# A change to a kernel

A Trainium2 kernel in raw Bass. Each change is traced through the code before it is run; then its result is given, and at the end why.

## The inputs

From the reference program:

~~~python
D_MODEL = 1024
BATCH = 1
SEQ = 512
DEPTH = 2
N_A_LAYERS = DEPTH // 2
N_B_LAYERS = DEPTH - N_A_LAYERS
D_FF = 4 * D_MODEL
NORM_EPS = 1e-6
NEG = -1e30
DIFF_HEAD_DIM = 64
DIFF_HEADS = D_MODEL // (2 * DIFF_HEAD_DIM)
Q_BLOCK = 128
REL_BUCKETS = 32
REL_MAX_DIST = 128
REL_HEADS = 2 * DIFF_HEADS
NSA_HEAD_DIM = 64
NSA_HEADS = D_MODEL // NSA_HEAD_DIM
NSA_KV_HEADS = 4
NSA_GROUP = NSA_HEADS // NSA_KV_HEADS
CMP_LEN = 32
CMP_STRIDE = 16
CMP_HIDDEN = 256
SLC_LEN = 64
SLC_TOPK = 16
SLC_FORCED_LOCAL = 2
FORCE_BONUS = 1e4
WINDOW = 512
NSA_Q_BLOCK = 32
NSA_IN_COLS = NSA_HEADS * NSA_HEAD_DIM + 3 * NSA_HEADS
KV_COLS = 6 * NSA_KV_HEADS * NSA_HEAD_DIM
DEPTH_2 = 1
D_MIX = D_MODEL
SSD_WIDTH = D_MIX // 2
SSD_HEAD_DIM = 64
SSD_HEADS = SSD_WIDTH // SSD_HEAD_DIM
SSD_GROUPS = 2
SSD_STATE = 128
SSD_CONV = 4
SSD_CHUNK = 128
ATTN_WIDTH = D_MIX // 4
ATTN_HEAD_DIM = 64
ATTN_HEADS = ATTN_WIDTH // ATTN_HEAD_DIM
ATTN_BLOCK = 128
CONV_KERNEL = 31
N_EXPERT_GROUPS = 4
def setup_inputs(seed=0):
    out = dict(first_inputs(seed))
    for name, value in second_inputs(seed + 1).items():
        if name != "x":
            out[name + "_2"] = value
    return out
def setup_inputs(seed=0):
    import zlib
    import numpy as np
    out = dict(_drawn_inputs(seed))
    spreads = {}
    factors = {'attn_norm': 4.241,
     'a_subln': 5.806,
     'kv_ada_b': 6.801,
     'kv_norm': 8.0,
     'cmp_pos': 4.323,
     'norm_mix_g_2': 5.763,
     'ssd_conv_b_2': 6.833,
     'ssd_d_2': 64.0,
     'ssd_norm_g_2': 8.0,
     'fox_f_bias_2': 48.872,
     'fox_norm_g_2': 8.0,
     'cm_conv_b_2': 8.0,
     'cm_ln_g_2': 8.0,
     'cm_ln_b_2': 8.0,
     'norm_ffn_g_2': 5.463,
     'b_router_group_2': 8.0,
     'b_router_expert_2': 8.0,
     'final_norm_g_2': 8.287}
    for name, (base, spread) in spreads.items():
        noise = np.random.default_rng([zlib.crc32(name.encode()), seed]).standard_normal(out[name].shape)
        drawn = base * np.exp(spread * noise) if base else spread * noise
        out[name] = __import__('jax').numpy.asarray(drawn.astype(out[name].dtype))
    for name, factor in factors.items():
        out[name] = (out[name] * factor).astype(out[name].dtype)
    return out
~~~

## The kernel

This version passes the check below. Parts that the changes do not touch are left out, as marked.

~~~python
import math
from contextlib import ExitStack
import numpy as np
import concourse.bass as bass
from concourse import mybir
F32 = mybir.dt.float32
I32 = mybir.dt.int32
U32 = mybir.dt.uint32
ACT = mybir.ActivationFunctionType
ALU = mybir.AluOpType
AX = mybir.AxisListType
P = 128
T = 512
NT = T // P
D = 1024
KT = D // P
CH = 4096
# ... lines 18 to 25 left out
NSA_G, NSA_R = 4, 4
N_CMP = 31
SSD_HEADS = 8
EXPERTS, EGROUPS, EPG = 32, 4, 8
D_EXP = 512
OVER = 9
# ... lines 32 to 38 stand in the diff
DIFF = 2 * DIFF_HEADS + 2
STREAM = {}
def stream_plan():
    at = 0
    for name, n in (("ada_a", ADA_A0), ("diff", DIFF), ("out_a", 2), ("mlp1_a", 16), ("mlp2_a", 16),
                    ("cmp", 3), ("nsa", 4 * NSA_G), ("out_b", 2), ("mlp1_b", 16), ("mlp2_b", 16),
# ... lines 45 to 64 left out
N_VEC = vec_plan()
CON = {}
def con_plan():
    at = 0
    for name, n in (("ident", 128), ("tri_ones", 512), ("neg_upper_t", 128), ("neg_future", 128),
                    ("bucket", 512), ("cmp_neg", 128), ("cmp_ok", 128), ("tri_strict", 128),
                    ("prio4", 4), ("prio32", 32), ("lt32", 32), ("blk", OVER), ("tie", 32), ("tie_rows", 1), ("row", 1), ("iota", 128), ("flip", 128),
                    ("edge", BLOCKS + OVER + 1), ("token", 8), ("choice", 8)):
        CON[name] = (at, n)
# ... lines 74 to 76 left out
class Chain:
    def __init__(self, eng, sem, base=0):
        self.eng, self.sem, self.base, self.n = eng, sem, base, 0
    def link(self, ins):
        self.n += 1
        ins.then_inc(self.sem, 1)
        self.eng.wait_ge(self.sem, self.base + self.n)
    def round(self, it, per_round, start=0):
        self.base, self.n = start + it * per_round, 0
# ... lines 86 to 104 left out
def con(m, name, rows=P):
# ... lines 106 to 138 left out
    return dve.scalar_tensor_tensor(w, w, 1.0, row, ALU.mult, ALU.mult, accum_out=out)
# ... lines 140 to 146 left out
def phase_start(nc, m):
    at, n = STREAM["ada_a"]
    with Phase(nc) as ph:
        sem = ph.sem
        small, consts, xin, sig, chn, cond_in, cond_ok, mod_done, bias_mm, bias_sb, lamc, sqd, paired, summed, rooted, inverse = (
            sem(s) for s in ("small", "consts", "xin", "sig", "chn", "cond_in", "cond_ok", "mod_done",
# ... lines 153 to 157 left out
        with nc.Block(no_gpsimd_drain=True) as block:
            @block.sync
            def _(sp):
                sp.dma_start(m.vec[:], m.d_vec).then_inc(small, 16)
                sp.dma_start(m.con[:], m.d_con).then_inc(consts, 16)
                sp.dma_start(m.xT[:], m.d_x.rearrange("(k p) t -> p k t", p=P)).then_inc(xin, 16)
# ... lines 164 to 166 left out
            def _(act):
                act.wait_ge(small, 16)
                act.activation(sg, m.vec[:, 0:16], ACT.Exp, scale=-1.0).then_inc(sig, 1)
# ... lines 170 to 172 left out
                act.activation(crow.rearrange("p (b n) -> p b n", b=2), m.ps[:, 1:3, :], ACT.Copy).then_inc(cond_ok, 1)
                act.wait_ge(xin, 16)
                for k in range(KT):
                    act.activation(m.hT[:, k, :], m.xT[:, k, :], ACT.Square).then_inc(sqd, 1)
# ... lines 177 to 186 left out
            def _(dve):
# ... lines 188 to 197 left out
                dve.tensor_tensor(m.cact[:], m.vec[:, 0:16], sg, ALU.mult).then_inc(sig, 1)
# ... lines 199 to 208 left out
                for k in range(0, KT, 2):
                    dve.wait_ge(sqd, k + 2)
                    dve.tensor_tensor(m.hT[:, k, :], m.hT[:, k, :], m.hT[:, k + 1, :], ALU.add).then_inc(paired, 1)
# ... lines 212 to 253 left out
    return dve.tensor_tensor(out.rearrange("p (i q) -> p i q", i=NT), con(m, "ident")[:, None, :].to_broadcast([P, NT, P]),
                             st[:, :, None].to_broadcast([P, NT, P]), ALU.mult)
# ... lines 256 to 285 left out
        ins = pe.matmul(out[:, i * P:(i + 1) * P], st[:, i:i + 1].to_broadcast([P, P]), con(m, "ident"),
                        start=True, stop=True)
    return ins
def keep_busy(m, pe, bank, n):
    for _ in range(n):
        pe.matmul(m.ps[:, bank, 0:P], con(m, "ident"), con(m, "ident"), start=True, stop=True)
def scale_rows(m, dve, outs, scaled, tiles=range(KT)):
    for j, (_, out) in enumerate(outs):
# ... lines 294 to 307 left out
    order = [("head", 0), ("mod", 2), ("mod", 3), ("head", 1)]
# ... lines 309 to 312 left out
def phase_diff(nc, m):
    at, _ = STREAM["diff"]
    b = m.big
    take = lambda o, n: b[:, o:o + n]
# ... lines 317 to 323 left out
    oT = m.oT
# ... lines 325 to 333 left out
    ident, flip = con(m, "ident"), con(m, "flip")
# ... lines 335 to 337 left out
    with Phase(nc) as ph:
# ... lines 339 to 349 left out
        with nc.Block(no_gpsimd_drain=True) as block:
# ... lines 351 to 364 left out
            def _(pe):
# ... lines 366 to 449 left out
                for h in range(heads):
                    more = h + 1 < heads
# ... lines 452 to 469 left out
            def _(act):
# ... lines 471 to 474 left out
                def v_evac(h):
# ... lines 476 to 478 left out
                    act.activation(vs, m.ps[:, 4, :], ACT.Copy).then_inc(v_sb, 1)
                def vt_evac(h):
# ... lines 481 to 483 left out
                    act.activation(vt[:, h % 2, :], m.ps[:, 2, :], ACT.Copy).then_inc(v_tok, 1)
# ... lines 485 to 490 left out
                def output(h):
                    act.wait_ge(pv, h + 1)
                    act.activation(oT[:, h, :], m.ps[:, 4, :], ACT.Copy).then_inc(o_sb, 1)
# ... lines 494 to 500 left out
                for h in range(heads):
                    more = h + 1 < heads
# ... lines 503 to 596 left out
def phase_residual(nc, m, name, actT, gate, gains, parts=(), silu=()):
# ... lines 598 to 622 left out
    with Phase(nc) as ph:
# ... lines 624 to 630 left out
        with nc.Block(no_gpsimd_drain=True) as block:
# ... lines 632 to 638 left out
            def _(pe):
# ... lines 640 to 647 left out
                def product(name, p, a, b, k0=None):
                    for k in range(4):
                        if k0 is not None:
                            ready(k0 + k)
                        ins = pe.matmul(out_of(name, p), a[:, k, :], b[:, k, :], start=(k == 0), stop=(k == 3))
                    ins.then_inc(prod, 1)
# ... lines 654 to 709 left out
            def _(act):
                for j, k in enumerate(silu):
                    act.wait_ge(normed, k + 1)
                    act.activation(actT[:, k, :], actT[:, k, :], ACT.Silu, bias=fl(m, "cm_ln_b")[:, j:j + 1]).then_inc(active, 1)
                act.activation(m.rs[:, 0:1], m.eps2[:], ACT.Sqrt)
                for h in range(2):
                    act.wait_ge(prod, order_of("P1", 2 * h + 1))
                    act.activation(p1_all[:, 2 * H * h:2 * H * (h + 1)], m.ps[:, 2 * h, :], ACT.Copy).then_inc(p1_ok, 1)
# ... lines 718 to 725 left out
                act.activation(m.st[:, 0:NT], m.ps[:, 0, 0:NT], ACT.Sqrt, bias=m.eps[:, 0:1], scale=1.0 / D).then_inc(rooted, 1)
# ... lines 727 to 800 left out
def phase_mlp(nc, m, name1, name2, shift, gate, cvec, mod_out, mod_bias, width, gains, inner=None):
    hid = m.big[:, :].rearrange("p (f t) -> p f t", f=32)
# ... lines 803 to 846 left out
    order = [4 * half + j for half in range(2) for j in (2, 3, 0, 1)]
# ... lines 848 to 864 left out
    with Phase(nc) as ph:
# ... lines 866 to 872 left out
        added, mod2_done, chn2, sqd, freed, sqd2, freed2, summed, whole, rooted, inverse = (
            sem(s) for s in ("added", "mod2_done", "chn2", "sqd", "freed", "sqd2",
                             "freed2", "summed", "whole", "rooted", "inverse"))
# ... lines 876 to 880 left out
        with nc.Block(no_gpsimd_drain=True) as block:
            @block.gpsimd
            def _(pool):
                if not fills:
                    return
                pool.memset(m.zero[:], 0.0).then_inc(zeroed, 1)
                pool.wait_ge(zeroed, 1)
                for h in range(2):
                    pool.dma_start(m.d_yt[:, h * T:(h + 1) * T].rearrange("(b p) n -> p b n", p=P),
                                   m.zero[:, None, :].to_broadcast([P, 2 * NT, T])).then_inc(m.zfill, 16)
# ... lines 891 to 895 left out
            def _(pe):
                def product(i, name, a, b, k0=None):
                    for k in range(4):
                        if k0 is not None:
                            pe.wait_ge(h_ok, k0 + k + 1)
                        ins = pe.matmul(place(i, name), a[:, k, :], b[:, k, :], start=(k == 0), stop=(k == 3))
                    ins.then_inc(prod, 1)
# ... lines 903 to 1024 left out
            def _(act):
# ... lines 1026 to 1032 left out
                act.activation(crow.rearrange("p (b n) -> p b n", b=2), m.ps[:, 5:7, :], ACT.Copy).then_inc(cond_ok, 1)
                for i, (c, q) in enumerate(pairs):
# ... lines 1035 to 1038 left out
                    act.activation(p1, place(i, "P1"), ACT.Copy).then_inc(p1_ok, 1)
# ... lines 1040 to 1047 left out
                for half in range(2):
# ... lines 1049 to 1051 left out
                    act.activation(v1, m.ps[:, bank["P1"], :], ACT.Copy).then_inc(v1_ok, 1)
# ... lines 1053 to 1059 left out
                if inner is None:
                    act.wait_ge(summed, 4)
                    act.activation(m.st[:, 0:NT], sums_at[:, 0, :], ACT.Sqrt, bias=m.eps[:, 0:1], scale=1.0 / D).then_inc(rooted, 1)
                else:
                    act.wait_ge(whole, 1)
                    act.activation(m.st[:, 0:NT], m.st[:, 0:NT], ACT.Sqrt, bias=m.eps2[:], scale=1.0 / D).then_inc(rooted, 1)
# ... lines 1066 to 1068 left out
            def _(dve):
# ... lines 1070 to 1094 left out
                for i, (c, q) in enumerate(pairs):
# ... lines 1096 to 1106 left out
                    dve.tensor_tensor(hid[:, g, H:T], u3, ps("P5"), ALU.add).then_inc(c22, 1)
# ... lines 1108 to 1110 left out
                    dve.tensor_tensor(hid[:, f, 0:H], p1, ps("P2"), ALU.add).then_inc(c11, 1)
                    ada(c, 2 * q, 2 * q + 1)
                    dve.wait_ge(prod, position(i, "P4"))
                    dve.tensor_tensor(hid[:, g, 0:H], u3, ps("P4"), ALU.add).then_inc(c21, 1)
                    dve.wait_ge(prod, position(i, "P3"))
                    dve.wait_ge(u4_ok, i + 1)
                    dve.tensor_tensor(hid[:, f, H:T], u4, ps("P3"), ALU.add).then_inc(c12, 1)
# ... lines 1118 to 1230 left out
def phase_cmp(nc, m):
    at, _ = STREAM["cmp"]
# ... lines 1233 to 1236 left out
    hid = b[:, 12288:12800].rearrange("p (s h g n) -> p s h g n", s=2, h=2, g=NSA_G)
    hkv = m.hkv
    with Phase(nc) as ph:
# ... lines 1240 to 1250 left out
        with nc.Block(no_gpsimd_drain=True) as block:
# ... lines 1252 to 1260 left out
            def _(pe):
# ... lines 1262 to 1294 left out
                pe.matmul(m.ps[:, 7, 0:192], con(m, "flip"), m.tmp[:, 0:192], start=True, stop=True).then_inc(gl, 1)
# ... lines 1296 to 1308 left out
            def _(act):
# ... lines 1310 to 1312 left out
                act.activation(m.tmp[:, 0:192], m.ps[:, 4, 0:192], ACT.Sigmoid).then_inc(act1, 1)
# ... lines 1314 to 1340 left out
def phase_nsa(nc, m):
    at, _ = STREAM["nsa"]
    b = m.big
    take = lambda o, n: b[:, o:o + n]
# ... lines 1345 to 1360 left out
    ident, flip = con(m, "ident"), con(m, "flip")
# ... lines 1362 to 1373 left out
    with Phase(nc) as ph:
# ... lines 1375 to 1382 left out
        with nc.Block(no_gpsimd_drain=True) as block:
# ... lines 1384 to 1401 left out
            def _(pe):
# ... lines 1403 to 1509 left out
                for n in range(units):
                    g, v = n // 4, n % 4
                    ahead, more = n + 1 < units, g + 1 < NSA_G
# ... lines 1513 to 1529 left out
            def _(act):
                def evac(g, v):
# ... lines 1532 to 1537 left out
                    else:
                        if j == 2 and g:
                            act.wait_ge(vtr, g)
                        act.activation(vT[64 * (j - 2):64 * (j - 2) + 64, :], m.ps[64:128, spot(g, v), :], ACT.Copy).then_inc(v_sb, 1)
                def v_evac(g):
                    act.wait_ge(vtr, g + 1)
                    act.activation(vt[:, g % 2, :, :], m.ps[:, 7, :].rearrange("p (k n) -> p k n", k=NT),
                                   ACT.Copy).then_inc(v_tok, 1)
# ... lines 1546 to 1557 left out
                for n in range(units):
                    g, v = n // 4, n % 4
                    ahead, more = n + 1 < units, g + 1 < NSA_G
# ... lines 1561 to 1569 left out
                    for c in range(3):
# ... lines 1571 to 1573 left out
                        act.activation(aT[:, 0, koff[c]:koff[c] + width[c]], m.ps[:, landing(c, 0), 0:width[c]],
                                       ACT.Copy).then_inc(tr_a, 1)
                    if v == 1:
# ... lines 1577 to 1579 left out
                        act.activation(pcT, m.ps[:, 4, :], ACT.Copy).then_inc(pct_sb, 1)
                    if v % 2 == 1:
                        p2 = v // 2
                        act.wait_ge(omm, 2 * g + p2 + 1)
                        act.activation(m.oT[:, 2 * g + p2, :], m.ps[:, 6, :], ACT.Copy).then_inc(o_sb, 1)
            @block.vector
            def _(dve):
# ... lines 1587 to 1640 left out
                for n in range(units):
                    g, v = n // 4, n % 4
                    ahead, more = n + 1 < units, g + 1 < NSA_G
# ... lines 1644 to 1672 left out
def phase_mix(nc, m):
    at, _ = STREAM["mix"]
# ... lines 1675 to 1712 left out
    ident, tri = con(m, "ident"), con(m, "tri_ones")[:, 0:P]
# ... lines 1714 to 1724 left out
    with Phase(nc) as ph:
# ... lines 1726 to 1740 left out
        with nc.Block(no_gpsimd_drain=True) as block:
# ... lines 1742 to 1749 left out
            def _(pe):
# ... lines 1751 to 1792 left out
                def b_rows(n):
                    g, c = steps[n]
                    pe.wait_ge(xd, n + 1)
                    pe.transpose(m.ps[:, 4, 0:P], xbc[:, 4 + g, c * P:(c + 1) * P], ident).then_inc(bt, 1)
# ... lines 1797 to 1948 left out
            def _(act):
                def raw_row(j):
                    act.wait_ge(tile_in, 5 + j)
                    act.activation(raw[:, j, 3:515], m.ps[:, tile_bank(4 + j), :], ACT.Copy).then_inc(ev_a, 1)
                def silu_row(j):
                    act.wait_ge(conv, j + 1)
                    act.activation(xbc[:, j, :], xbc[:, j, :], ACT.Silu, bias=fl(m, "ssd_conv_b")[:, j:j + 1]).then_inc(sig, 1)
                def query_key(n):
                    act.wait_ge(tile_in, n + 1)
                    out = (kk if n % 2 else q)[:, (n - 12) // 2, :]
                    act.activation(out, m.ps[:, tile_bank(n), :], ACT.Copy, scale=1.0 if n % 2 else SCALE).then_inc(ev_a, 1)
                def decays(n):
# ... lines 1961 to 1971 left out
                    act.activation(btok[:, n % 2, :], m.ps[:, 4, 0:P], ACT.Copy).then_inc(btc, 1)
                def key_row(h, bank):
                    act.wait_ge(nbs, h + 1)
                    act.activation(nb[h], m.ps[:, bank, :], ACT.Copy).then_inc(nbc, 1)
# ... lines 1976 to 1987 left out
                def copies(n):
                    for c in range(3):
# ... lines 1990 to 1992 left out
                        act.activation(aT[0][:, koff[c]:koff[c] + width[c]], m.ps[:, landing(c, 0), 0:width[c]],
                                       ACT.Copy).then_inc(tr_a, 1)
                def pair(n, j):
                    act.activation(sqa[n], m.oT[:, j, :], ACT.Square).then_inc(sqd, 1)
                    if n:
                        act.wait_ge(paired, n)
                    act.activation(sqb, m.oT[:, j + 1, :], ACT.Square).then_inc(sqd, 1)
# ... lines 2000 to 2005 left out
                act.activation(v[:, :, :], m.ps[:, 2:6, 0:256], ACT.Copy).then_inc(vread, 1)
# ... lines 2007 to 2048 left out
                act.activation(m.oT[:, 4, :], m.ps[:, 1, :], ACT.Copy).then_inc(o_sb, 1)
# ... lines 2050 to 2056 left out
                act.activation(sq4[0], m.oT[:, 4, :], ACT.Square).then_inc(sqd, 1)
                act.wait_ge(pv, 2)
                act.activation(sq4[1], m.ps[:, 1, :], ACT.Square).then_inc(sqd, 1)
                act.activation(m.oT[:, 5, :], m.ps[:, 1, :], ACT.Copy).then_inc(o_sb, 1)
# ... lines 2061 to 2063 left out
            def _(dve):
# ... lines 2065 to 2090 left out
                def masked(n):
# ... lines 2092 to 2099 left out
                    dve.tensor_tensor(hn(dm[:, n % 2, :]), hn(dm[:, n % 2, :]),
                                      con(m, "neg_upper_t")[:, None, :].to_broadcast([P, 4, P]), ALU.add).then_inc(msk, 1)
# ... lines 2102 to 2117 left out
                def z_gate(j):
# ... lines 2119 to 2121 left out
                    dve.scalar_tensor_tensor(m.oT[:, j, :], m.oT[:, j, :], 0.5, zt[:, j % 2, :], ALU.mult, ALU.mult).then_inc(zo, 1)
# ... lines 2123 to 2202 left out
                for n in range(8):
# ... lines 2204 to 2223 left out
                    else:
                        dve.wait_ge(yd, n + 1)
                        for j in range(2):
                            dve.scalar_tensor_tensor(m.oT[:, 2 * g + j, :], xbc[:, 2 * g + j, :], fl(m, "ssd_d")[:, 2 * g + j:2 * g + j + 1],
# ... lines 2228 to 2234 left out
                for j in range(2):
                    dve.tensor_tensor(m.oT[:, 6 + j, :], cv[:, j, :], mean, ALU.subtract).then_inc(cent, 1)
# ... lines 2237 to 2251 left out
def load_order():
# ... lines 2253 to 2256 left out
    for t in range(BLOCKS):
        if t + 1 < BLOCKS - 1:
            stages += [("g", t + 1), ("u", t + 1)]
        elif t + 1 == BLOCKS:
# ... lines 2261 to 2263 left out
    pinned = [x for x in loads if x[2] < PINNED]
    return places, pinned + [x for x in loads if x[2] >= PINNED]
def ranks_of(place):
    return [place] if place < FULL else [2 * place - FULL, 2 * place - FULL + 1]
# ... lines 2268 to 2274 stand in the diff
    if rank >= PINNED:
        e = sp.value_load(m.order[0:1, rank:rank + 1], min_val=0, max_val=EXPERTS - 1)
    w = {"g": m.d_gate, "u": m.d_up, "d": m.d_down}[kind]
    sp.dma_start(weight_buffers(m)[i % WBUF], w[bass.ds(e, 1), :, :].rearrange("o p n -> p (o n)")
                 ).then_inc(m.wfull[i % WBUF], 16)
def expert_rows(m):
    return m.big[:, 14336:16384].rearrange("p (s n) -> p s n", s=2)
def phase_route(nc, m):
    rows = m.big[:, 8192:12288].rearrange("p (i n) -> p i n", i=NT)
    s = m.tmp
    at = [0]
# ... lines 2286 to 2291 stand in the diff
    ge = take(NT * EGROUPS).rearrange("p (i n) -> p i n", i=NT)
    hot = [take(NT * EXPERTS).rearrange("p (i n) -> p i n", i=NT) for _ in range(2)]
    both = take(NT * EXPERTS).rearrange("p (i n) -> p i n", i=NT)
# ... lines 2295 to 2307 stand in the diff
    row_of = m.big[:, 12288:13312].rearrange("p (n r) -> p n r", n=2 * NT)
    step = m.big[:, 13824:13824 + 8 * (PL + 1)].rearrange("p (n b) -> p n b", n=2 * NT)
    in_block = m.big[:, 14080:14080 + 8 * PL].rearrange("p (n b) -> p n b", n=2 * NT)
    table = m.big[:, 15360:15360 + 24 * PL].rearrange("p (n v b) -> p n v b", n=2 * NT, v=3)
    block_of = take(2 * NT)
    xt0 = expert_rows(m)[:, 0, :]
    bufs = weight_buffers(m)
    ident = con(m, "ident")
    bc = lambda a, n: a[:, :, None].to_broadcast([P, NT, n])
    ibc = lambda a, n: a[:, None, :].to_broadcast([P, NT, n])
    with Phase(nc) as ph:
        sem = ph.sem
        tr, ev, logit, chn, eg, expd, marked, counted, base_in, prefix, slotted, ordered, hs, h_ok = (
            sem(x) for x in ("tr", "ev", "logit", "chn", "eg", "expd", "marked", "counted", "base_in", "prefix",
                             "slotted", "ordered", "hs", "h_ok"))
        picked, compared, ranked, placed, xpick, xa, zeroed = (sem(x) for x in (
            "picked", "compared", "ranked", "placed", "xpick", "xa", "zeroed"))
        gate_in, gate_ok, tables, tabled = (sem(x) for x in ("gate_in", "gate_ok", "tables", "tabled"))
        outs = [(m.mod2[:, 24:32], m.hT)]
        with nc.Block(no_gpsimd_drain=True) as block:
            @block.tensor
            def _(pe):
                wr = fl(m, "w_route").rearrange("p (k n) -> p k n", k=KT)
                for k in range(KT):
                    gated = pe.matmul(m.ps[:, 4 + k // 4, (k % 4) * P:(k % 4 + 1) * P],
                                      m.mod2[:, 40 + k:41 + k].to_broadcast([P, P]), ident, start=True, stop=True)
                gated.then_inc(gate_in, 1)
                for k in range(KT):
                    pe.wait_ge(h_ok, k + 1)
                    for i in range(NT):
                        last = pe.matmul(m.ps[:, i, 0:36], m.hT[:, k, i * P:(i + 1) * P], wr[:, k, :],
                                         start=(k == 0), stop=(k == KT - 1))
                last.then_inc(logit, 1)
                for i in range(NT):
# ... lines 2342 to 2345 left out
                    for k in range(KT):
                        last = pe.transpose(m.ps[:, 4 + 2 * (i % 2) + k // 4, (k % 4) * P:(k % 4 + 1) * P],
                                            m.hT[:, k, i * P:(i + 1) * P], ident)
# ... lines 2349 to 2364 left out
                for k in range(KT):
# ... lines 2366 to 2372 left out
                    if k % 4 == 3:
                        last.then_inc(xpick, 1)
# ... lines 2375 to 2388 left out
            def _(act):
                shift_rows(act, outs, hs, h_ok)
                act.wait_ge(gate_in, 1)
                act.activation(gate_rows(m).rearrange("p (b n) -> p b n", b=2), m.ps[:, 4:6, :], ACT.Copy).then_inc(gate_ok, 1)
                act.wait_ge(eg, 1)
                act.activation(ge, ge, ACT.Exp).then_inc(expd, 1)
                for i in range(NT):
                    act.wait_ge(tr, i + 1)
                    act.activation(rows[:, i, :].rearrange("p (b n) -> p b n", b=2), m.ps[:, 4 + 2 * (i % 2):6 + 2 * (i % 2), :],
                                   ACT.Copy).then_inc(ev, 1)
                    act.wait_ge(ev, i + 1)
                    act.dma_start(m.d_xt[i * P:(i + 1) * P, :], rows[:, i, :]).then_inc(m.written, 16)
                act.wait_ge(eg, 2)
                act.activation(sc[:, 4, :], sc[:, 4, :], ACT.Exp).then_inc(expd, 1)
                for h in range(2):
                    act.wait_ge(xpick, h + 1)
                    act.activation(xt0[:, 512 * h:512 * h + 512], m.ps[:, 4 + h, :], ACT.Copy).then_inc(xa, 1)
            @block.vector
            def _(dve):
# ... lines 2408 to 2456 left out
                dve.tensor_scalar(less[0:EXPERTS, :], key[0:EXPERTS, :], key_rows[0:EXPERTS, 0:1], None, ALU.is_lt).then_inc(compared, 1)
# ... lines 2458 to 2463 left out
                for i in range(NT):
                    dve.tensor_scalar(pick[:, i, :], con(m, "iota"), first[:, i:i + 1], None, ALU.is_equal).then_inc(picked, 1)
# ... lines 2466 to 2479 left out
                c1.link(dve.tensor_scalar(base, rank, float(P // 2), float(FULL * P // 2), ALU.mult, ALU.add))
                c1.link(dve.scalar_tensor_tensor(base, rank, float(P), base, ALU.mult, ALU.min))
                c1.link(dve.tensor_tensor(sl2, sl, ibc(cap, EXPERTS), ALU.is_ge))
                c1.link(dve.tensor_tensor(sl, sl, ibc(base, EXPERTS), ALU.add))
                c1.link(dve.tensor_tensor(jump, cap, base, ALU.add))
                dve.wait_ge(prefix, 1)
                c1.link(dve.tensor_copy(start, m.ps[:, 6, 0:EXPERTS]))
                c1.link(dve.tensor_tensor(incl, start, over, ALU.add))
                c1.link(dve.tensor_scalar(start, start, float(P), float(BLOCKS * P), ALU.mult, ALU.add))
                c1.link(dve.tensor_tensor(jump, start, jump, ALU.subtract))
                c1.link(dve.tensor_tensor(sl2, sl2, ibc(jump, EXPERTS), ALU.mult))
# ... lines 2491 to 2496 left out
                c1.link(dve.tensor_tensor(step, slot[:, :, None].to_broadcast([P, 2 * NT, PL + 1]),
                                          con(m, "edge")[:, None, :].to_broadcast([P, 2 * NT, PL + 1]), ALU.is_ge))
# ... lines 2499 to 2502 left out
                for n, a in enumerate((con(m, "token"), con(m, "choice"), m.wts[:].rearrange("p j i -> p (j i)"))):
                    dve.tensor_tensor(table[:, :, n, :], in_block, over_pl(a), ALU.mult).then_inc(chn, 1)
                    c1.n += 1
                dve.wait_ge(chn, c1.base + c1.n)
                for j in range(2):
                    dve.tensor_tensor(row_of[:, NT * j:NT * (j + 1), :],
                                      con(m, "iota")[:, None, :].to_broadcast([P, NT, P]),
# ... lines 2510 to 2515 left out
                c1.link(dve.tensor_tensor(cmp, con(m, "blk")[:, :, None].to_broadcast([P, OVER, EXPERTS]),
                                          incl[:, None, :].to_broadcast([P, OVER, EXPERTS]), ALU.is_ge))
                c1.link(dve.tensor_reduce(bex, cmp, AX.X, ALU.add))
                c1.link(dve.tensor_scalar(bex, bex, float(EXPERTS - 1), None, ALU.min))
                c1.link(dve.tensor_copy(m.bexp[:, 0:OVER], bex))
                c1.link(dve.tensor_copy(m.bexp[:, OVER:OVER + 1], incl[:, EXPERTS - 1:EXPERTS]))
            @block.sync
            def _(sp):
# ... lines 2524 to 2531 stand in the diff
                pool.wait_ge(m.written, 16 * NT)
# ... lines 2533 to 2552 stand in the diff
            "xtr", "xa", "xd", "g_ok", "u_ok", "sil", "hid_ok", "htr", "ht_ok", "dn", "ya", "yb"))
        turned, kept, spread_ok, loose, placed, joined = (sem(x) for x in (
            "turned", "kept", "spread_ok", "loose", "placed", "joined"))
        yo = [sem(f"yo{j}") for j in range(2)]
        yin = [sem(f"yin{j}") for j in range(NT)]
        tail = FinalNorm(m, sem)
        def weights(kind, t):
            return [i for i, x in enumerate(LOADS) if x[:2] == (kind, t)]
        with nc.Block(no_gpsimd_drain=True) as block:
            @block.sync
            def _(sp):
                stage = {"g": g_ok, "u": u_ok, "d": dn}
                for i in range(WBUF, len(LOADS)):
                    kind, t, _ = LOADS[i - WBUF]
# ... lines 2567 to 2574 left out
                for i in range(NT):
                    for j in range(2):
                        sp.dma_start(yrows[j][:, i, :], m.d_yt[j * T + i * P:j * T + (i + 1) * P, :]).then_inc(yin[i], 16)
                tail.store(sp, 0)
            @block.gpsimd
            def _(pool):
                pool.wait_ge(m.zfill, 32)
# ... lines 2582 to 2588 stand in the diff
                        col = BLOCKS + OVER + PLACES[t]
                        pool.indirect_dma_start(m.d_yt, bass.IndirectOffsetOnAxis(ap=m.idx[:, col:col + 1], axis=0),
                                                y[:, t % 2, :], None, bounds_check=2 * T - 1, oob_is_err=False
                                                ).then_inc(yo[t % 2], 16)
            @block.tensor
            def _(pe):
                def product(kind, t, outs, left, k, width):
                    own = weights(kind, t)
                    for c, out in enumerate(outs):
                        for h, i in enumerate(own):
                            a, z = (0, P) if len(own) == 1 else (64 * h, 64 * h + 64)
                            ins = pe.matmul(out[a:z, :], left[:, k * P + a:k * P + z],
                                            bufs[i % WBUF][:, k * width + c * 512:k * width + (c + 1) * 512],
                                            start=(k == 0), stop=(k == (KT if width == 512 else 4) - 1))
                    return ins
                def front(t):
                    s = t % 2
                    pe.wait_ge(m.xin[s], 16 * ((t + 1) // 2))
# ... lines 2607 to 2613 stand in the diff
                    for j, (kind, done) in enumerate((("g", g_ok), ("u", u_ok))):
                        for i in weights(kind, t):
                            pe.wait_ge(m.wfull[i % WBUF], 16 * (i // WBUF + 1))
                        for k in range(KT):
                            ins = product(kind, t, [m.ps[:, 2 + 2 * s + j, :]], xt[:, s, :], k, 512)
                        ins.then_inc(done, 1)
                def down(t):
# ... lines 2621 to 2627 stand in the diff
                            ins = pe.transpose(m.ps[:, 1, i * P:(i + 1) * P], m.xT[:, t - 1, i * P:(i + 1) * P], ident)
                        ins.then_inc(turned, 1)
                    pe.wait_ge(ht_ok, t + 1)
                    for i in weights("d", t):
                        pe.wait_ge(m.wfull[i % WBUF], 16 * (i // WBUF + 1))
                    if t:
# ... lines 2634 to 2640 stand in the diff
                for t in range(BLOCKS):
                    if 1 <= t + 1 < last:
                        front(t + 1)
                    elif t == last:
                        front(t)
                    down(t)
                pe.wait_ge(spread_ok, 1)
                for h, done in enumerate((ya, yb)):
                    pe.wait_ge(done, BLOCKS)
                    for i in range(NT):
                        pe.matmul(m.ps[:, 2 * i + h, :], spread[:, i * P:(i + 1) * P], y[:, last % 2, h * 512:(h + 1) * 512],
                                  start=True, stop=True).then_inc(loose, 1)
            @block.scalar
            def _(act):
                def x_half(t):
                    act.wait_ge(xtr, t + 1)
# ... lines 2657 to 2667 stand in the diff
                    hid_turned(t)
                    gate(t + 1)
                hid_turned(last - 1)
                x_half(last)
                gate(last)
# ... lines 2673 to 2676 left out
            def _(dve):
                c1 = Chain(dve, placed)
                def x_half(t):
                    dve.wait_ge(xtr, t + 1)
                    dve.tensor_copy(xt[:, t % 2, 512:1024], m.ps[:, 1, :]).then_inc(xd, 1)
                def product(t):
# ... lines 2683 to 2689 stand in the diff
                        dve.tensor_copy(m.xT[:, t - 1, :], m.ps[:, 1, :]).then_inc(kept, 1)
                def rows_out(t):
                    s = t % 2
                    dve.wait_ge(dn, t + 1)
                    if 2 <= t:
                        dve.wait_ge(yo[s], 16 * (t // 2))
                    for h, done in enumerate((ya, yb)):
                        dve.scalar_tensor_tensor(y[:, s, h * 512:(h + 1) * 512], m.ps[:, 6 + h, :],
                                                 m.wt[:, PLACES[t]:PLACES[t] + 1], gate_rows(m)[:, h * 512:(h + 1) * 512],
                                                 ALU.mult, ALU.mult).then_inc(done, 1)
                dve.sem_inc(xd, 1)
                product(0)
                for i in range(NT):
                    ins = dve.tensor_scalar(spread[:, i * P:(i + 1) * P], con(m, "iota"), float(i * P),
                                            m.xf[:, PLACES[last]:PLACES[last] + 1], ALU.add, ALU.is_equal)
                ins.then_inc(spread_ok, 1)
                x_half(1)
                for t in range(last - 1):
                    product(t + 1)
# ... lines 2709 to 2714 left out
                product(last)
                for n in range(2 * NT):
# ... lines 2717 to 2720 left out
                    c1.link(dve.tensor_tensor(token_rows(m, i), token_rows(m, i), yrows[j][:, i, :].rearrange(
                        "p (k q) -> p k q", k=KT), ALU.add))
                for h in range(2):
                    for i in range(NT):
                        dve.wait_ge(loose, NT * h + i + 1)
                        add_rows(m, dve, i, h).then_inc(joined, 1)
                        if h and i:
# ... lines 2728 to 2734 stand in the diff
def gate_rows(m):
# ... lines 2736 to 2742 stand in the diff
    own = m.xT[:, 4 * h:4 * h + 4, i * P:(i + 1) * P]
    return dve.tensor_tensor(own, own, m.ps[:, 2 * i + h, :].rearrange("p (k q) -> p k q", k=4), ALU.add)
class FinalNorm:
    def __init__(self, m, sem):
        self.m = m
# ... lines 2748 to 2751 left out
    def squares(self, act, joined, before):
        m = self.m
        for i in range(NT):
            act.wait_ge(joined, before + NT + i + 1)
            act.activation(m.tmp[:, D:2 * D].rearrange("p (k q) -> p k q", k=KT), token_rows(m, i), ACT.Square,
                           accum_out=m.st[:, i:i + 1]).then_inc(self.squared, 1)
            act.wait_ge(self.squared, i + 1)
            act.activation(m.st[:, i:i + 1], m.st[:, i:i + 1], ACT.Sqrt, bias=m.eps[:, 0:1], scale=1.0 / D
# ... lines 2760 to 2769 left out
    def store(self, sp, again):
        m = self.m
        for i in range(NT):
            sp.wait_ge(self.ready, i + 1)
            sp.dma_start(m.d_out[i * P:(i + 1) * P, :], self.out[:, i, :]).then_inc(m.stored, 16)
# ... lines 2775 to 2781 stand in the diff
        sem = ph.sem
        xtr, xa, xd, g_ok, u_ok, sil, hid_ok, htr, ht_ok, dn, ya, yb, xin, spread_ok, loose, joined = (sem(s) for s in (
            "xtr", "xa", "xd", "g_ok", "u_ok", "sil", "hid_ok", "htr", "ht_ok", "dn", "ya", "yb", "xin", "spread_ok",
            "loose", "joined"))
        wfull = [sem(f"wover{j}") for j in range(3)]
        tail = FinalNorm(m, sem)
        with nc.Block(no_gpsimd_drain=True) as block:
            @block.sync
            def _(sp):
                for n in range(OVER):
# ... lines 2792 to 2794 left out
                    for j, w in enumerate((m.d_gate, m.d_up, m.d_down)):
                        sp.dma_start(bufs[j], w[bass.ds(e, 1), :, :].rearrange("o p n -> p (o n)")).then_inc(wfull[j], 16)
# ... lines 2797 to 2800 left out
            def _(pool):
                for n in range(OVER):
                    if n:
                        pool.wait_ge(xtr, n)
                    gather_rows(m, pool, x, BLOCKS + n).then_inc(xin, 16)
            @block.tensor
            def _(pe):
                for n in range(OVER):
                    pe.wait_ge(xin, 16 * (n + 1))
                    if n:
                        pe.wait_ge(joined, 2 * NT * n)
                    for k in range(KT):
                        ins = pe.transpose(m.ps[:, k // 4, (k % 4) * P:(k % 4 + 1) * P], x[:, k * P:(k + 1) * P], ident)
# ... lines 2814 to 2816 left out
                    for j, done in ((0, g_ok), (1, u_ok)):
                        pe.wait_ge(wfull[j], 16 * (n + 1))
                        for k in range(KT):
                            ins = pe.matmul(m.ps[:, 2 + j, :], xt[:, k * P:(k + 1) * P], bufs[j][:, k * 512:(k + 1) * 512],
                                            start=(k == 0), stop=(k == KT - 1))
                        ins.then_inc(done, 1)
                    pe.wait_ge(hid_ok, n + 1)
                    for k in range(4):
                        ins = pe.transpose(m.ps[:, 0, k * P:(k + 1) * P], hid[:, k * P:(k + 1) * P], ident)
                    ins.then_inc(htr, 1)
                    pe.wait_ge(ht_ok, n + 1)
# ... lines 2828 to 2840 left out
            def _(act):
                for n in range(OVER):
                    act.wait_ge(xtr, n + 1)
                    act.activation(xt[:, 0:512], m.ps[:, 0, :], ACT.Copy).then_inc(xa, 1)
                    act.wait_ge(g_ok, n + 1)
                    act.activation(hid[:, :], m.ps[:, 2, :], ACT.Silu).then_inc(sil, 1)
                    act.wait_ge(htr, n + 1)
                    act.activation(ht[:, :], m.ps[:, 0, :], ACT.Copy).then_inc(ht_ok, 1)
                tail.squares(act, joined, 2 * NT * (OVER - 1))
            @block.vector
            def _(dve):
                for n in range(OVER):
# ... lines 2853 to 2862 left out
                    dve.wait_ge(sil, n + 1)
                    dve.tensor_tensor(hid[:, :], hid[:, :], m.ps[:, 3, :], ALU.mult).then_inc(hid_ok, 1)
# ... lines 2865 to 2887 left out
def build(nc, A, out=None, upto=99, debug=None):
# ... lines 2889 to 2899 left out
    with ExitStack() as ctx:
        sb = lambda name, shape, dt=F32: ctx.enter_context(nc.sbuf_tensor(name, shape, dt))
        m.xT = sb("xT", [P, KT, T])
        m.hT = sb("hT", [P, KT, T])
        m.ring = sb("ring", [P, RING, CH])
        m.big = sb("big", [P, 16384])
        m.tmp = sb("tmp", [P, 2048])
        m.rs = sb("rs", [P, T])
        m.vec = sb("vec", [P, N_VEC])
        m.con = sb("con", [P, N_CON])
# ... lines 2910 to 2919 left out
        m.oT = sb("oT", [P, KT, T])
        m.written = ctx.enter_context(nc.semaphore("written"))
# ... lines 2922 to 2925 left out
        m.wfull = [ctx.enter_context(nc.semaphore(f"wfull{j}")) for j in range(WBUF)]
        m.xin = [ctx.enter_context(nc.semaphore(f"xin{j}")) for j in range(2)]
        m.zfill = ctx.enter_context(nc.semaphore("zfill"))
# ... lines 2929 to 2935 left out
        m.order = sb("order", [P, EXPERTS], I32)
        m.zero = sb("zero", [P, T])
# ... lines 2938 to 2945 left out
        m.ps = ctx.enter_context(nc.psum_tensor("ps", [P, 8, 512], F32))
# ... lines 2947 to 2997 left out
def arrays_of(I):
    I = {k: np.asarray(v) for k, v in I.items()}
# ... lines 3000 to 3030 left out
    vec = np.zeros((P, N_VEC), np.float32)
# ... lines 3032 to 3119 left out
~~~

## The check

Each version is built for the chip and then run in the instruction-level simulator with its race detector on. The run must end, and the outputs must be finite and agree with the reference within bounds. A version can fail by a data race, a semaphore race, a deadlock, NaN or inf, wrong values, a read of memory that it has not written, or a refusal by the build. The simulator fills memory that was never written with NaN and refuses most reads of bytes that still belong to an earlier tile. The race detector takes semaphore waits and drains, with what follows from them, as order. Queue order serves between TensorE's matmuls and transposes, except in the row-tile case below; on another engine it does not order a compute instruction's write after an earlier compute instruction's read, whatever the distance. It also counts as data races, when nothing orders them, two engines on one PSUM bank and 32-partition quadrant, reads included; two matmuls from different row tiles of one tiling mode into one bank and quadrant; and two Pool instructions in which different Q7 cores both read or both write the same 16 partitions, the cores being counted from each operand's start partition. A wait on an engine's compute instruction covers its earlier compute instructions. Most reads of SBUF or PSUM bytes last written under another tensor's name are refused, padding included.

## Change 1, to the kernel above

~~~diff
--- before.py
+++ after.py
@@ -32,7 +32,7 @@
 FULL = 8
 PAIRS = (EXPERTS - FULL) // 2
 BLOCKS = FULL + PAIRS
-WBUF = 8
+WBUF = 9
 PINNED = 2
 ABSENT = 4096
 ADA_A0 = 2
@@ -2268,7 +2268,7 @@
 PLACES, LOADS = load_order()
 def weight_buffers(m):
     return [m.big[:, 0:CH], m.big[:, CH:2 * CH]] + [m.ring[:, (N_STREAM + j) % RING, :] for j in range(RING)] + [
-        m.oT[:].rearrange("p k t -> p (k t)"), m.hT[:].rearrange("p k t -> p (k t)")]
+        m.oT[:].rearrange("p k t -> p (k t)"), m.hT[:].rearrange("p k t -> p (k t)"), m.big[:, 2 * CH:3 * CH]]
 def load_expert(m, sp, i):
     kind, t, rank = LOADS[i]
     e = rank
@@ -2286,6 +2286,9 @@
     def take(n):
         at[0] += n
         return s[:, at[0] - n:at[0]]
+    cmp = take(OVER * EXPERTS).rearrange("p (b e) -> p b e", b=OVER)
+    bex = take(OVER)
+    incl = take(EXPERTS)
     lg3 = take(NT * 36).rearrange("p (i n) -> p i n", i=NT)
     gl, el = lg3[:, :, 0:EGROUPS], lg3[:, :, EGROUPS:36]
     gq = take(NT * EGROUPS).rearrange("p (i n) -> p i n", i=NT)
@@ -2295,13 +2298,11 @@
     sl = take(NT * EXPERTS).rearrange("p (i n) -> p i n", i=NT)
     sl2 = take(NT * EXPERTS).rearrange("p (i n) -> p i n", i=NT)
     sc = take(NT * 8).rearrange("p (j i) -> p j i", j=8)
-    cnt, over, start, tmp32, incl, key, rank, base, cap, jump, less, more, at_rank = (take(EXPERTS) for _ in range(13))
+    cnt, over, start, tmp32, key, rank, base, cap, jump, less, more, at_rank = (take(EXPERTS) for _ in range(12))
     key_rows, rank_rows = take(1), take(1)
     ahead = take(NT * EXPERTS).rearrange("p (i n) -> p i n", i=NT)
     first = take(NT)
     nbc = take(2)
-    cmp = take(OVER * EXPERTS).rearrange("p (b e) -> p b e", b=OVER)
-    bex = take(OVER)
     assert at[0] <= 2048
     pick = m.big[:, 13312:13824].rearrange("p (i n) -> p i n", i=NT)
     PL = BLOCKS + OVER
@@ -2524,8 +2525,11 @@
                 for i in range(HELD_EARLY, WBUF):
                     if LOADS[i][2] >= PINNED:
                         sp.wait_ge(ordered, 1)
-                    if i == WBUF - 1:
+                    if i == 7:
                         sp.wait_ge(tr, NT)
+                    elif i == 8:
+                        sp.wait_ge(xpick, 2)
+                        sp.wait_ge(m.written, 16 * NT)
                     load_expert(m, sp, i)
             @block.gpsimd
             def _(pool):
@@ -2533,20 +2537,21 @@
                 pool.wait_ge(xpick, 2)
                 pool.wait_ge(slotted, 1)
                 for t in (1, 2):
-                    gather_rows(m, pool, gathered_rows(m)[:, t % 2, :], PLACES[t]).then_inc(m.xin[t % 2], 16)
+                    gather_rows(m, pool, gathered_rows(m)[t % 2], PLACES[t]).then_inc(m.xin[t % 2], 16)
 def phase_experts(nc, m):
     b = m.big
     bufs = weight_buffers(m)
     two = lambda o, n: b[:, o:o + 2 * n].rearrange("p (s n) -> p s n", s=2)
     xb = gathered_rows(m)
     xt = expert_rows(m)
-    hid = two(12288, 512)
-    ht = two(13312, 512)
-    y = two(10240, 1024)
+    hid = [m.vec[:, D:D + 512], m.rs[:]]
+    unused = CON["tri_ones"][0] + D
+    ht = [m.zero[:], m.con[:, unused:unused + 512]]
+    y = two(12288, 1024)
     ident = con(m, "ident")
     spread = m.tmp[:, 0:T]
     last = BLOCKS - 1
-    yrows = [bufs[j].rearrange("p (i n) -> p i n", i=NT) for j in range(2)]
+    yrows = [bufs[j % WBUF].rearrange("p (i n) -> p i n", i=NT) for j in (len(LOADS) - 8, len(LOADS) - 7)]
     with Phase(nc) as ph:
         sem = ph.sem
         xtr, xa, xd, g_ok, u_ok, sil, hid_ok, htr, ht_ok, dn, ya, yb = (sem(x) for x in (
@@ -2582,7 +2587,7 @@
                 for t in range(BLOCKS):
                     if 3 <= t + 2 < BLOCKS:
                         pool.wait_ge(xtr, t + 1)
-                        gather_rows(m, pool, xb[:, t % 2, :], PLACES[t + 2]).then_inc(m.xin[t % 2], 16)
+                        gather_rows(m, pool, xb[t % 2], PLACES[t + 2]).then_inc(m.xin[t % 2], 16)
                     if t < last:
                         pool.wait_ge(ya, t + 1)
                         pool.wait_ge(yb, t + 1)
@@ -2607,7 +2612,7 @@
                     if t >= 3:
                         pe.wait_ge(kept, min(t - 2, KT))
                     for k in range(KT):
-                        ins = pe.transpose(m.ps[:, k // 4, (k % 4) * P:(k % 4 + 1) * P], xb[:, s, k * P:(k + 1) * P], ident)
+                        ins = pe.transpose(m.ps[:, k // 4, (k % 4) * P:(k % 4 + 1) * P], xb[s][:, k * P:(k + 1) * P], ident)
                     ins.then_inc(xtr, 1)
                     pe.wait_ge(xa, t + 1)
                     pe.wait_ge(xd, t + 1)
@@ -2621,7 +2626,7 @@
                     s = t % 2
                     pe.wait_ge(hid_ok, t + 1)
                     for k in range(4):
-                        ins = pe.transpose(m.ps[:, 0, k * P:(k + 1) * P], hid[:, s, k * P:(k + 1) * P], ident)
+                        ins = pe.transpose(m.ps[:, 0, k * P:(k + 1) * P], hid[s][:, k * P:(k + 1) * P], ident)
                     ins.then_inc(htr, 1)
                     if 1 <= t <= KT:
                         for i in range(NT):
@@ -2634,7 +2639,7 @@
                         pe.wait_ge(ya, t)
                         pe.wait_ge(yb, t)
                     for k in range(4):
-                        ins = product("d", t, [m.ps[:, 6, :], m.ps[:, 7, :]], ht[:, s, :], k, D)
+                        ins = product("d", t, [m.ps[:, 6, :], m.ps[:, 7, :]], ht[s], k, D)
                     ins.then_inc(dn, 1)
                 for done in (xtr, g_ok, u_ok):
                     pe.sem_inc(done, 1)
@@ -2657,11 +2662,12 @@
                     act.activation(xt[:, t % 2, 0:512], m.ps[:, 0, :], ACT.Copy).then_inc(xa, 1)
                 def gate(t):
                     act.wait_ge(g_ok, t + 1)
-                    act.activation(hid[:, t % 2, :], m.ps[:, 2 + 2 * (t % 2), :], ACT.Silu).then_inc(sil, 1)
+                    act.activation(hid[t % 2], m.ps[:, 2 + 2 * (t % 2), :], ACT.Silu).then_inc(sil, 1)
                 def hid_turned(t):
                     act.wait_ge(htr, t + 1)
-                    act.activation(ht[:, t % 2, :], m.ps[:, 0, :], ACT.Copy).then_inc(ht_ok, 1)
+                    act.activation(ht[t % 2], m.ps[:, 0, :], ACT.Copy).then_inc(ht_ok, 1)
                 act.sem_inc(xa, 1)
+                act.wait_ge(m.zfill, 32)
                 gate(0)
                 for t in range(last - 1):
                     x_half(t + 1)
@@ -2683,7 +2689,7 @@
                     s = t % 2
                     dve.wait_ge(u_ok, t + 1)
                     dve.wait_ge(sil, t + 1)
-                    dve.tensor_tensor(hid[:, s, :], hid[:, s, :], m.ps[:, 3 + 2 * s, :], ALU.mult).then_inc(hid_ok, 1)
+                    dve.tensor_tensor(hid[s], hid[s], m.ps[:, 3 + 2 * s, :], ALU.mult).then_inc(hid_ok, 1)
                 def tile_turned(t):
                     if 1 <= t <= KT:
                         dve.wait_ge(turned, t)
@@ -2728,7 +2734,7 @@
                             tail.scaled(dve, i - 1, 0)
                 tail.scaled(dve, NT - 1, 0)
 def gathered_rows(m):
-    return m.big[:, 8192:10240].rearrange("p (s n) -> p s n", s=2)
+    return [m.vec[:, 0:D], m.tmp[:, D:2 * D]]
 def gather_rows(m, pool, out, place):
     return pool.indirect_dma_start(out, None, m.d_xt, bass.IndirectOffsetOnAxis(ap=m.idx[:, place:place + 1], axis=0),
                                    bounds_check=T - 1, oob_is_err=False)
@@ -2736,7 +2742,7 @@
     at = CON["tri_ones"][0]
     return m.con[:, at:at + D]
 def final_gain(m):
-    return m.big[:, 8192 + D * ((BLOCKS - 2) % 2):8192 + D * ((BLOCKS - 2) % 2) + D]
+    return gathered_rows(m)[(BLOCKS - 2) % 2]
 def token_rows(m, i):
     return m.xT[:, :, i * P:(i + 1) * P]
 def add_rows(m, dve, i, h):
@@ -2775,7 +2781,7 @@
 def phase_over_blocks(nc, m):
     b = m.big
     bufs = weight_buffers(m)[0:2] + [m.oT[:].rearrange("p k t -> p (k t)")]
-    x, y = gathered_rows(m)[:, BLOCKS % 2 ^ 1, :], b[:, 10240:11264]
+    x, y = gathered_rows(m)[BLOCKS % 2 ^ 1], b[:, 10240:11264]
     xt, hid, ht, spread = b[:, 14336:15360], b[:, 12288:12800], b[:, 13312:13824], m.tmp[:, 0:T]
     ident = con(m, "ident")
     with Phase(nc) as ph:
~~~

### Trace

1. The diff, hunk by hunk.
- `WBUF` 8 to 9: the modulus of weight slots and the number of `m.wfull` semaphores.
- `weight_buffers`: ninth entry `m.big[:, 8192:12288]`.
- `phase_route` scratch: `cmp`, `bex`, `incl` move to the front of `m.tmp`.
- Route SP loop: index 7 keeps `wait_ge(tr, NT)`; index 8 waits `xpick` 2 and `m.written` 64.
- Route gathers: `gathered_rows(m)[t % 2]`, now a list.
- `phase_experts`: `hid` in `vec[:,1024:1536]` and `rs`; `ht` in `zero` and `con`; `y` at `big[:,12288:14336]`; `yrows` by load number.
- Gather, transpose, product, gate and `hid_turned` lines take list indexing.
- ACT gains `act.wait_ge(m.zfill, 32)`.
- `gathered_rows`: `vec[:,0:1024]` and `tmp[:,1024:2048]`; `final_gain` follows; over blocks take list entry 1.

2. Slot list. The old list of 8 is two `big` slots, RING ring slots, `oT`, `hT`, so RING = 4 matches WBUF 8, and the new list has 9. Load i < 8 keeps buffer i, so earlier preloads keep their place. `m.wfull` is built with `range(WBUF)`, so `wfull8` exists.

3. Load 8 in route. `rows = m.big[:, 8192:12288]` is the same memory. ACT writes it (`ev`), `act.dma_start(... rows[:, i, :]).then_inc(m.written, 16)` reads it four times: 64 = `16 * NT`, the full count, and by the Trainium skill's DMA page only a full count means all data moved. PE reads it for the picks that end in `xpick`; h = 0 and 1 give 2. Both are waited. ACT's evacuations precede their DMAs through `ev`. Other scratch in `big` starts at 12288. Could SP block something that feeds `xpick`? Load 8 is the last in that loop, after load 7, and the printed PE and ACT lines need no later SP instruction. Ordered.

4. Scratch in `m.tmp`. Offsets: cmp 0..288, bex 297, incl 329, lg3 473, gq 489, ge 505, hot 761, both 889, sl 1017, sl2 1145, sc 1177, twelve rows 1561, two columns 1563, ahead 1691, first 1695, nbc 1697, `block_of` 1705. The assert holds, the total being unchanged.

5. Gather t=1 writes `tmp[:,1024:2048]` while route may still run. Which late accesses are up there? The pool waits `written`, `xpick` and `slotted`. The DVE tail is `cmp`, `bex`, `incl`, `m.bexp`: all below 329 now, which explains the move. `slot`, `over`, `base` and `block_of` lie above 1024 or may do so. They feed `step`, `table` and the index tables, and the gather's `m.idx` depends on those. The increment of `slotted` is left out, but it must follow the write of `m.idx` that the gather reads. A wait on DVE's instruction covers its earlier ones. ACT's `sc[:,4,:]` exponential feeds `m.wts`, read by `table`, so it precedes as well. PE's `prefix` read is waited by DVE before `start`. Closed on the printed lines.

6. Gather t=2 writes `vec[:,0:1024]`. Route's readers of `vec`: PE's `wr`, used for `logit` before `xpick` on PE; DVE's router biases come before the selection. Those in ACT `shift_rows` lie in `m.mod2`, not in `vec`; they feed `h_ok`, which PE needs before `logit`. All precede the three waits. Is any `fl(m, ...)` field read in experts afterwards? None is printed; the writer of `final_gain` is left out.

7. `hid`. `vec[:,1024:1536]` needs N_VEC of at least 1536; `vec_plan` is left out, so the total cannot be formed. `m.rs` is `[P, T]`, 512 columns. Per block: ACT writes `hid[t%2]`, DVE multiplies after `sil`, PE transposes after `hid_ok`. Gate(2) rewrites `hid[0]`: ACT has by then passed `hid_turned(0)`, which waited `htr` 1, PE's last read of `hid[0]`. Loop t=1: `x_half(2)`, then the next gate stands after `hid_turned(1)` or 0; the names changed but the order did not. At the end `gate(19)` reuses slot 1, whose block 17 was turned. Closed.

8. `ht[0]` = `m.zero`, which two broadcast DMAs read, `.then_inc(m.zfill, 16)` twice = 32. The new ACT wait stands before `gate(0)`, hence before `hid_turned(0)`. It is the full count from an earlier phase, with no dependency back on ACT. Width T = 512. Closed by `act.wait_ge(m.zfill, 32)`.

9. `ht[1]`: ident 0..128, tri_ones 128..640, neg_upper_t 768, neg_future 896, bucket 1408, cmp_neg 1536, cmp_ok 1664. `unused` = 128+1024 = 1152, so 1152..1664: tail of bucket, cmp_neg, cmp_ok. `gate_rows` ends at 1152; `tri_strict` begins at 1664. Does anything after need those three? The names belong to the earlier phases, and the printed route, experts and over lines use `ident`, `iota`, `blk`, `edge`, `token`, `choice`. Exact fit, no overlap. ACT's rewrite of `ht[s]` at t+2 follows `htr` t+3, which PE signals after `down(t)`'s matmuls on the same queue. Closed.

10. `y` at 12288..14336: `xt` begins at 14336, buffer 8 ends at 12288. Route's `row_of`, `pick`, `step` and `in_block` (to 14312) are dead by the experts phase. The y protocol with `yo` and `loose` is unchanged.

11. Recycling. Load i waits for the use of load i-9 through `LOADS[i - WBUF]`, and PE waits `16 * (i // WBUF + 1)` on `wfull[i % WBUF]`. For i = 9: buffer 0, value 32, issued after load 0 is used. Middle i = 50: buffer 5, value 96. Last i = 95: buffer 5, value 16*11 = 176; loads 5, 14, ..., 95 number 11. One more slot only loosens the waits, so no cycle is added.

12. `yrows`. Blocks = 8+12 = 20; loads = 8*3+12*6 = 96 if the left-out order ends on pairs, as the two-load handling suggests. 96-8 = 88, mod 9 = 7: `hT`; 89 mod 9 = 8: `big[8192:12288]`. Before, 88 and 89 mod 8 gave 0 and 1: the same loads. Successors 97 and 98 do not exist, so nothing is loaded over them. Their release wait is left out, but it concerns the same loads. Buffer 8 is disjoint from y and xt; the final block's loads 90..95 take buffers 0..5. Closed as far as printed.

13. Could `FinalNorm.out` (left out) lie in `hT`? `scaled` on DVE comes after all additions of `yrows` and after `loose`, which PE issues after its last weight read. Even then the old contents are dead.

14. `final_gain`: (20-2)%2 = 0, `vec[:,0:1024]`, last gathered for block 18, the same slot number as before. `squares` writes `tmp[:,1024:2048]`, slot 1, last read by the transposes of block 19; `joined` follows `loose`, which follows them on PE. The over phase gathers into entry 20%2^1 = 1, `tmp[:,1024:2048]`, sparing the gain in slot 0 and `spread` at 0..512; its squares come after every `joined`. Its y at 10240 and weights in `big[0:8192]` meet no live data.

15. Operand legality: the gathers write SBUF from the Pool queue; hid, ht and xb are full 128-partition slices, so all stationary operands start at partition 0. No index such as `hid[:, s, :]` is left on a list in the printed lines.

16. Weighing. The riskiest accesses are load 8 over `rows`, closed by `sp.wait_ge(m.written, 16 * NT)` with `xpick` 2, and the early gather into `tmp`, closed by moving `incl`, `cmp` and `bex` below 1024. What remains open is unseen: the width of `vec`, later readers of `vec[:,0:1024]` or `rs`, and the SP tail. No fault is found; the forecast is a pass.

Verdict before the run: it passes the check (chance of passing: 80 in 100).

### Result

The version passed the check. It also gave the right result on a Trainium2 chip.

## Why change 1 passed

A near version failed with a data race:

~~~text
RaceCondition: Single-core race (core 0)
WRITE(big) without proper synchronization with prior op READ(big) that updates written to 16, but this WRITE only waited on written >= 0. Both are SDMA packets (numbered per (queue, engine) ring, over the whole run, in the order their producers registered them): prior is packets on HWDGE queue of Activation (qActDynamicHW) engines 0,1,2,3,4,5,6,7,8,9,10,11,12,13,14,15 (#5 on engine 0); current is packets on HWDGE queue of SP (qSPDynamicHW) engines 0,1,2,3,4,5,6,7,8,9,10,11,12,13,14,15 (#154 on engine 0): different DMA queues, and nothing but a waited semaphore orders packets across queues. Rem [cut]
[cut]
~~~

From that version to this one:

~~~diff
--- before.py
+++ after.py
@@ -2530,4 +2530,5 @@
                     elif i == 8:
                         sp.wait_ge(xpick, 2)
+                        sp.wait_ge(m.written, 16 * NT)
                     load_expert(m, sp, i)
             @block.gpsimd
~~~

The easiest place to break is load 8. `weight_buffers` gains `m.big[:, 2 * CH:3 * CH]`, columns 8192 to 12288, and in `phase_route` those are exactly `rows = m.big[:, 8192:12288]`. ACT fills `rows` and stores them to `m.d_xt` with four `act.dma_start(...)`, each `.then_inc(m.written, 16)`. With `WBUF = 9`, SP already preloads a weight there in route.

Two kinds of reader must be finished. `sp.wait_ge(xpick, 2)` covers TensorE's pick work. `sp.wait_ge(m.written, 16 * NT)`, value 64, covers the four stores' reads. The first cannot stand for the second: `xpick` counts TensorE instructions, and nothing in it follows the completion of the ACT queue's DMAs.

The near version lacks only the second wait. Its message names a WRITE of `big` by SP's queue against a READ of `big` by Activation's queue "that updates written to 16", while the write "only waited on written >= 0". Likely the pair is load 8 and the first store of `rows`. The deciding rule is in the message, and the Trainium skill's DMA page agrees: DMAs on different queues are ordered only by a waited completion semaphore, at its full count.

Two other moves can be followed on printed lines: `act.wait_ge(m.zfill, 32)` before `m.zero` becomes `ht[0]`, and `cmp`, `bex`, `incl` placed below column 1024, clear of the early gather.

The trace in hindsight. The forecast was right. Step 3 decided it: it found the overlap with `rows`, the four stores and the value 64, which is what the near version's message confirms.

Two details are false. Step 14 says that the over phase's squares come "after every `joined`": `squares` waits for `before + NT + i + 1`, which is 69 of 72 for the first tile and reaches 72 only for the last. The transposes that last read `tmp[:,1024:2048]` precede those joins all the same, so its conclusion stands. Step 5 says "`cmp`, `bex`, `incl`, `m.bexp`: all below 329". Only the first three lie there, ending at 288, 297 and 329; `m.bexp` is not taken from `m.tmp`, so the conclusion stands. The offsets of step 4, the columns of step 9 and the load counts of steps 11 and 12 recount correctly.

Step 3's pick reads, step 5's `slotted`, step 6's biases and later readers, step 7's width of `vec`, step 12's load order and step 13's `FinalNorm` place rested on left-out lines. The pass settles these for the checker, and the chip run gave the right result.

To carry over. When a prefetch slot is added over memory that an earlier phase still stores out by DMA on another queue, check that the prefetch is ordered, by a wait of its own queue or a chain of waits, behind the full completion count of those stores, and not only behind the compute readers.
